# Placement of the tail buffers (last expert-pair output and second layer-norm gain and bias) inside the expert-weight ring

A Trainium2 kernel in raw Bass, reviewed for correctness before it was run.

## The reference

~~~python
import jax
import jax.numpy as jnp
from jax import lax
import numpy as np
D_MODEL = 2048
BATCH = 1
SEQ = 256
DEPTH = 1
HEAD_DIM = 128
NSA_HEADS = 8
NSA_KV_HEADS = 2
NSA_GROUP = NSA_HEADS // NSA_KV_HEADS
CMP_BLOCK = 32
CMP_STRIDE = 16
SEL_BLOCK = 64
N_SEL = 16
WINDOW = 512
SEL_QUERY_BLOCK = 64
FORCE_BONUS = 1e4
DSA_HEADS = 8
KV_LATENT = 256
IDX_HEADS = 4
IDX_DIM = 64
DSA_TOPK_MAX = 256
QUERY_BLOCK = 128
GMLP_GROUPS = 8
GMLP_GROUP_DIM = 128
GMLP_WIDTH = GMLP_GROUPS * GMLP_GROUP_DIM
GMLP_CHUNK = 128
N_BRANCHES = 3
BRANCH_WIDTH = D_MODEL // 2
KV_COLS = NSA_KV_HEADS * HEAD_DIM
IN_SPLITS = (NSA_HEADS * HEAD_DIM,
             KV_COLS, KV_COLS,
             KV_COLS, KV_COLS,
             KV_COLS, KV_COLS,
             NSA_HEADS * 3,
             DSA_HEADS * HEAD_DIM,
             KV_LATENT,
             IDX_HEADS * IDX_DIM,
             IDX_DIM,
             IDX_HEADS,
             2 * GMLP_WIDTH,
             N_BRANCHES * D_MODEL)
IN_COLS = sum(IN_SPLITS)
N_GROUPS = 4
EXPERTS_PER_GROUP = 4
N_EXPERTS = N_GROUPS * EXPERTS_PER_GROUP
EXPERT_TOPK = 2
D_EXPERT = 512
DEEPNORM_ALPHA = (2 * DEPTH) ** 0.25
DEEPNORM_BETA = (8 * DEPTH) ** -0.25
LN_EPS = 1e-5
NEG_BIG = -1e30
kernel_name = 'hybrid_nsa_dsa_gmlp_hmoe_deepnorm'
def _split_cols(h, sizes):
    out, start = [], 0
    for n in sizes:
        out.append(h[..., start:start + n])
        start += n
    return out
def _layer_norm(x, g, b):
    xf = x.astype(jnp.float32)
    mu = jnp.mean(xf, axis=-1, keepdims=True)
    var = jnp.mean(jnp.square(xf - mu), axis=-1, keepdims=True)
    return ((xf - mu) * lax.rsqrt(var + LN_EPS) * g + b).astype(x.dtype)
def _rms_norm(x, g):
    xf = x.astype(jnp.float32)
    return (xf * lax.rsqrt(jnp.mean(xf * xf, axis=-1, keepdims=True) + LN_EPS) * g).astype(x.dtype)
def _masked_softmax(s, valid):
    s = jnp.where(valid, s.astype(jnp.float32), NEG_BIG)
    p = jax.nn.softmax(s, axis=-1)
    return jnp.where(valid, p, 0.0)
def _alibi_slopes(n_heads):
    return 2.0 ** (-8.0 * jnp.arange(1, n_heads + 1, dtype=jnp.float32) / n_heads)
def _nsa_mixer(q, k_cmp, v_cmp, k_slc, v_slc, k_win, v_win, gates, cmp_w1, cmp_w2, cmp_pe, slopes):
    B, S = q.shape[:2]
    scale = HEAD_DIM ** -0.5
    slopes_g = slopes.reshape(NSA_KV_HEADS, NSA_GROUP)
    t_pos = jnp.arange(S)
    n_cmp = (S - CMP_BLOCK) // CMP_STRIDE + 1
    blk_idx = jnp.arange(n_cmp)[:, None] * CMP_STRIDE + jnp.arange(CMP_BLOCK)[None, :]
    def compress(x, w1, w2, pe):
        xb = x[:, blk_idx] + pe[None, None, :, None, :]
        xb = jnp.moveaxis(xb, 3, 2).reshape(B, n_cmp, NSA_KV_HEADS, CMP_BLOCK * HEAD_DIM)
        return jax.nn.gelu(xb @ w1) @ w2
    kc = compress(k_cmp, cmp_w1[0], cmp_w2[0], cmp_pe[0])
    vc = compress(v_cmp, cmp_w1[1], cmp_w2[1], cmp_pe[1])
    cmp_start = jnp.arange(n_cmp) * CMP_STRIDE
    dist_c = (t_pos[:, None] - (cmp_start + CMP_BLOCK - 1)[None, :]).astype(jnp.float32)
    s_c = jnp.einsum('bthgd,bihd->bhgti', q, kc) * scale - slopes_g[:, :, None, None] * dist_c
    p_c = _masked_softmax(s_c, dist_c >= 0)
    o_cmp = jnp.einsum('bhgti,bihd->bthgd', p_c.astype(q.dtype), vc)
    n_slc = S // SEL_BLOCK
    slc_start = jnp.arange(n_slc) * SEL_BLOCK
    overlap = ((cmp_start[:, None] < slc_start[None, :] + SEL_BLOCK)
               & (cmp_start[:, None] + CMP_BLOCK > slc_start[None, :])).astype(jnp.float32)
    imp = jnp.einsum('bhgti,ij->bhtj', p_c, overlap)
    cur = t_pos // SEL_BLOCK
    j = jnp.arange(n_slc)[None, :]
    blk_valid = j <= cur[:, None]
    forced = (j == 0) | (j == cur[:, None]) | (j == cur[:, None] - 1)
    imp = jnp.where(blk_valid, imp + jnp.where(forced, FORCE_BONUS, 0.0), NEG_BIG)
    n_sel = min(N_SEL, n_slc)
    _, sel = lax.top_k(imp, n_sel)
    ks = k_slc.reshape(B, n_slc, SEL_BLOCK, NSA_KV_HEADS, HEAD_DIM).transpose(0, 3, 1, 2, 4)
    vs = v_slc.reshape(B, n_slc, SEL_BLOCK, NSA_KV_HEADS, HEAD_DIM).transpose(0, 3, 1, 2, 4)
    qb_len = SEL_QUERY_BLOCK
    nqb = S // qb_len
    q_blocks = q.reshape(B, nqb, qb_len, NSA_KV_HEADS, NSA_GROUP, HEAD_DIM).swapaxes(0, 1)
    sel_blocks = sel.reshape(B, NSA_KV_HEADS, nqb, qb_len, n_sel).transpose(2, 0, 1, 3, 4)
    b_ix = jnp.arange(B)[:, None, None, None]
    h_ix = jnp.arange(NSA_KV_HEADS)[None, :, None, None]
    n_keys = n_sel * SEL_BLOCK
    def sel_attend(args):
        qb, sb, start = args
        kg = ks[b_ix, h_ix, sb]
        vg = vs[b_ix, h_ix, sb]
        t = start + jnp.arange(qb_len)
        s_pos = sb[..., None] * SEL_BLOCK + jnp.arange(SEL_BLOCK)
        dist = (t[None, None, :, None, None] - s_pos).astype(jnp.float32)
        s = (jnp.einsum('bqhgd,bhqnld->bhgqnl', qb, kg) * scale
             - slopes_g[None, :, :, None, None, None] * dist[:, :, None])
        p = _masked_softmax(s.reshape(B, NSA_KV_HEADS, NSA_GROUP, qb_len, n_keys),
                            (dist >= 0).reshape(B, NSA_KV_HEADS, 1, qb_len, n_keys))
        return jnp.einsum('bhgqk,bhqkd->bqhgd', p.astype(qb.dtype),
                          vg.reshape(B, NSA_KV_HEADS, qb_len, n_keys, HEAD_DIM))
    o_slc = lax.map(sel_attend, (q_blocks, sel_blocks, jnp.arange(nqb) * qb_len))
    o_slc = o_slc.swapaxes(0, 1).reshape(B, S, NSA_KV_HEADS, NSA_GROUP, HEAD_DIM)
    nwb = S // QUERY_BLOCK
    span = WINDOW + QUERY_BLOCK
    kp = jnp.pad(k_win, ((0, 0), (WINDOW, 0), (0, 0), (0, 0)))
    vp = jnp.pad(v_win, ((0, 0), (WINDOW, 0), (0, 0), (0, 0)))
    win_idx = jnp.arange(nwb)[:, None] * QUERY_BLOCK + jnp.arange(span)[None, :]
    kw = kp[:, win_idx]
    vw = vp[:, win_idx]
    t_w = jnp.arange(nwb)[:, None] * QUERY_BLOCK + jnp.arange(QUERY_BLOCK)[None, :]
    s_w = win_idx - WINDOW
    dist_w = t_w[:, :, None] - s_w[:, None, :]
    valid_w = (dist_w >= 0) & (dist_w < WINDOW) & (s_w[:, None, :] >= 0)
    qw = q.reshape(B, nwb, QUERY_BLOCK, NSA_KV_HEADS, NSA_GROUP, HEAD_DIM)
    s = (jnp.einsum('bnqhgd,bnkhd->bhgnqk', qw, kw) * scale
         - slopes_g[:, :, None, None, None] * dist_w.astype(jnp.float32))
    p = _masked_softmax(s, valid_w)
    o_win = jnp.einsum('bhgnqk,bnkhd->bnqhgd', p.astype(q.dtype), vw)
    o_win = o_win.reshape(B, S, NSA_KV_HEADS, NSA_GROUP, HEAD_DIM)
    g = jax.nn.sigmoid(gates.astype(jnp.float32)).astype(q.dtype).reshape(B, S, NSA_KV_HEADS, NSA_GROUP, 3)
    o = g[..., 0:1] * o_cmp + g[..., 1:2] * o_slc + g[..., 2:3] * o_win
    return o.reshape(B, S, NSA_HEADS * HEAD_DIM)
def _dsa_mixer(q, c_kv, q_idx, k_idx, w_idx, w_uk, w_uv, kv_norm_g, slopes):
    B, S = q.shape[:2]
    c = _rms_norm(c_kv, kv_norm_g)
    q_lat = jnp.einsum('bthd,hcd->bthc', q, w_uk) * (HEAD_DIM ** -0.5)
    topk = min(DSA_TOPK_MAX, S // 4)
    nqb = S // QUERY_BLOCK
    s_pos = jnp.arange(S)
    def blk(a):
        return a.reshape((B, nqb, QUERY_BLOCK) + a.shape[2:]).swapaxes(0, 1)
    def attend(args):
        ql, qi, wi, start = args
        t = start + jnp.arange(QUERY_BLOCK)
        rel = jax.nn.relu(jnp.einsum('bqhd,bsd->bqhs', qi, k_idx))
        score = jnp.einsum('bqhs,bqh->bqs', rel, wi).astype(jnp.float32)
        score = jnp.where(s_pos[None, None, :] <= t[None, :, None], score, -jnp.inf)
        _, sel = lax.top_k(score, topk)
        cg = jax.vmap(lambda cb, ib: cb[ib])(c, sel)
        dist = (t[None, :, None] - sel).astype(jnp.float32)
        logits = (jnp.einsum('bqhc,bqkc->bhqk', ql, cg)
                  - slopes[None, :, None, None] * dist[:, None])
        p = _masked_softmax(logits, (dist >= 0)[:, None])
        return jnp.einsum('bhqk,bqkc->bqhc', p.astype(cg.dtype), cg)
    o_lat = lax.map(attend, (blk(q_lat), blk(q_idx), blk(w_idx), jnp.arange(nqb) * QUERY_BLOCK))
    o_lat = o_lat.swapaxes(0, 1).reshape(B, S, DSA_HEADS, KV_LATENT)
    o = jnp.einsum('bthc,hcd->bthd', o_lat, w_uv)
    return o.reshape(B, S, DSA_HEADS * HEAD_DIM)
def _gmlp_mixer(uv, ln_g, ln_b, w_s, b_s):
    B, S = uv.shape[:2]
    z = jax.nn.gelu(uv)
    u, v = z[..., :GMLP_WIDTH], z[..., GMLP_WIDTH:]
    v = _layer_norm(v, ln_g, ln_b)
    nc = S // GMLP_CHUNK
    v = v.reshape(B, nc, GMLP_CHUNK, GMLP_GROUPS, GMLP_GROUP_DIM)
    causal = jnp.tril(jnp.ones((GMLP_CHUNK, GMLP_CHUNK), dtype=bool))
    w = jnp.where(causal[None], w_s, 0.0).astype(v.dtype)
    mixed = jnp.einsum('gts,bcsgd->bctgd', w, v) + b_s.T[None, None, :, :, None]
    return u * mixed.reshape(B, S, GMLP_WIDTH)
def _hier_moe(x, wg_r, bg_r, we_r, be_r, w_gate, w_up, w_down):
    B, S, D = x.shape
    xt = x.reshape(B * S, D)
    n_tok = B * S
    group_prob = jax.nn.softmax((xt @ wg_r + bg_r).astype(jnp.float32), axis=-1)
    gp, gi = lax.top_k(group_prob, 1)
    exp_logits = (xt @ we_r + be_r).astype(jnp.float32).reshape(n_tok, N_GROUPS, EXPERTS_PER_GROUP)
    in_group = exp_logits[jnp.arange(n_tok), gi[:, 0]]
    top_logits, ei = lax.top_k(in_group, EXPERT_TOPK)
    weights = gp * jax.nn.softmax(top_logits, axis=-1)
    expert_id = gi * EXPERTS_PER_GROUP + ei
    combine = jnp.sum(jax.nn.one_hot(expert_id, N_EXPERTS, dtype=jnp.float32) * weights[..., None], axis=1)
    h = jax.nn.silu(jnp.einsum('td,edf->etf', xt, w_gate)) * jnp.einsum('td,edf->etf', xt, w_up)
    h = h * combine.T[:, :, None].astype(h.dtype)
    return jnp.einsum('etf,efd->td', h, w_down).reshape(B, S, D)
def setup_inputs(seed: int = 0) -> dict:
    key = jax.random.key(seed)
    ks = jax.random.split(key, 25)
    def nrm(k, shape, scale):
        return jax.random.normal(k, shape, jnp.float32) * scale
    L, D, W = DEPTH, D_MODEL, BRANCH_WIDTH
    return {
        'x': nrm(ks[0], (BATCH, SEQ, D), 1.0),
        'w_in': nrm(ks[1], (L, D, IN_COLS), D ** -0.5),
        'cmp_w1': nrm(ks[2], (L, 2, CMP_BLOCK * HEAD_DIM, HEAD_DIM), (CMP_BLOCK * HEAD_DIM) ** -0.5),
        'cmp_w2': nrm(ks[3], (L, 2, HEAD_DIM, HEAD_DIM), HEAD_DIM ** -0.5),
        'cmp_pe': nrm(ks[4], (L, 2, CMP_BLOCK, HEAD_DIM), 0.1),
        'w_uk': nrm(ks[5], (L, DSA_HEADS, KV_LATENT, HEAD_DIM), KV_LATENT ** -0.5),
        'w_uv': nrm(ks[6], (L, DSA_HEADS, KV_LATENT, HEAD_DIM), KV_LATENT ** -0.5),
        'kv_norm_g': 1.0 + nrm(ks[7], (L, KV_LATENT), 0.01),
        'gmlp_ln_g': 1.0 + nrm(ks[8], (L, GMLP_WIDTH), 0.01),
        'gmlp_ln_b': nrm(ks[9], (L, GMLP_WIDTH), 0.01),
        'gmlp_w_s': nrm(ks[10], (L, GMLP_GROUPS, GMLP_CHUNK, GMLP_CHUNK), GMLP_CHUNK ** -0.5),
        'gmlp_b_s': 1.0 + nrm(ks[11], (L, GMLP_GROUPS, GMLP_CHUNK), 0.1),
        'w_branch': nrm(ks[12], (L, N_BRANCHES, W, D), W ** -0.5 * DEEPNORM_BETA),
        'w_out': nrm(ks[13], (L, D, D), D ** -0.5 * DEEPNORM_BETA),
        'ln1_g': 1.0 + nrm(ks[14], (L, D), 0.01),
        'ln1_b': nrm(ks[15], (L, D), 0.01),
        'router_group_w': nrm(ks[16], (L, D, N_GROUPS), D ** -0.5),
        'router_group_b': nrm(ks[17], (L, N_GROUPS), 0.01),
        'router_expert_w': nrm(ks[18], (L, D, N_EXPERTS), D ** -0.5),
        'router_expert_b': nrm(ks[19], (L, N_EXPERTS), 0.01),
        'expert_w_gate': nrm(ks[20], (L, N_EXPERTS, D, D_EXPERT), D ** -0.5),
        'expert_w_up': nrm(ks[21], (L, N_EXPERTS, D, D_EXPERT), D ** -0.5 * DEEPNORM_BETA),
        'expert_w_down': nrm(ks[22], (L, N_EXPERTS, D_EXPERT, D), D_EXPERT ** -0.5 * DEEPNORM_BETA),
        'ln2_g': 1.0 + nrm(ks[23], (L, D), 0.01),
        'ln2_b': nrm(ks[24], (L, D), 0.01),
    }
def reference(x, w_in, cmp_w1, cmp_w2, cmp_pe, w_uk, w_uv, kv_norm_g, gmlp_ln_g, gmlp_ln_b,
              gmlp_w_s, gmlp_b_s, w_branch, w_out, ln1_g, ln1_b, router_group_w, router_group_b,
              router_expert_w, router_expert_b, expert_w_gate, expert_w_up, expert_w_down,
              ln2_g, ln2_b):
    B, S, D = x.shape
    slopes = _alibi_slopes(NSA_HEADS)
    for l in range(DEPTH):
        h = x @ w_in[l]
        (q_a, k_c, v_c, k_s, v_s, k_w, v_w, g_nsa, q_b, c_kv, q_idx, k_idx, w_idx,
         uv, g_merge) = _split_cols(h, IN_SPLITS)
        kv_shape = (B, S, NSA_KV_HEADS, HEAD_DIM)
        o_a = _nsa_mixer(q_a.reshape(B, S, NSA_KV_HEADS, NSA_GROUP, HEAD_DIM),
                         k_c.reshape(kv_shape), v_c.reshape(kv_shape),
                         k_s.reshape(kv_shape), v_s.reshape(kv_shape),
                         k_w.reshape(kv_shape), v_w.reshape(kv_shape),
                         g_nsa, cmp_w1[l], cmp_w2[l], cmp_pe[l], slopes)
        o_b = _dsa_mixer(q_b.reshape(B, S, DSA_HEADS, HEAD_DIM), c_kv,
                         q_idx.reshape(B, S, IDX_HEADS, IDX_DIM), k_idx, w_idx,
                         w_uk[l], w_uv[l], kv_norm_g[l], slopes)
        o_c = _gmlp_mixer(uv, gmlp_ln_g[l], gmlp_ln_b[l], gmlp_w_s[l], gmlp_b_s[l])
        branches = jnp.stack([o_a, o_b, o_c], axis=2)
        y = jnp.einsum('bsnw,nwd->bsnd', branches, w_branch[l])
        gates = jax.nn.sigmoid(g_merge.astype(jnp.float32)).astype(x.dtype).reshape(B, S, N_BRANCHES, D)
        mixed = jnp.sum(gates * y, axis=2) @ w_out[l]
        x = _layer_norm(DEEPNORM_ALPHA * x + mixed, ln1_g[l], ln1_b[l])
        ffn = _hier_moe(x, router_group_w[l], router_group_b[l], router_expert_w[l], router_expert_b[l],
                        expert_w_gate[l], expert_w_up[l], expert_w_down[l])
        x = _layer_norm(DEEPNORM_ALPHA * x + ffn, ln2_g[l], ln2_b[l])
    return x
_drawn_inputs = setup_inputs
def setup_inputs(seed=0):
    import zlib
    import numpy as np
    out = dict(_drawn_inputs(seed))
    spreads = {}
    factors = {'cmp_pe': 8.0,
     'kv_norm_g': 8.0,
     'gmlp_ln_g': 37.055,
     'gmlp_ln_b': 64.0,
     'gmlp_b_s': 4.917,
     'ln1_g': 5.121,
     'ln1_b': 5.001,
     'router_group_b': 8.0,
     'router_expert_b': 23.328,
     'ln2_g': 191.258,
     'ln2_b': 188.638}
    for name, (base, spread) in spreads.items():
        noise = np.random.default_rng([zlib.crc32(name.encode()), seed]).standard_normal(out[name].shape)
        drawn = base * np.exp(spread * noise) if base else spread * noise
        out[name] = jnp.asarray(drawn.astype(out[name].dtype))
    for name, factor in factors.items():
        out[name] = (out[name] * factor).astype(out[name].dtype)
    return out
~~~

## The kernel before

This version failed with a data race:

~~~text
RaceCondition: Single-core race (core 0)
WRITE(l2g_151) without proper synchronization with prior op WRITE(mraw7_139) that updates mlanded7 to 176, but this WRITE only waited on mlanded7 >= 160. Both are SDMA packets (numbered per (queue, engine) ring, over the whole run, in the order their producers registered them): prior is packets on HWDGE queue of SP (qSPDynamicHW) engines 0,1,2,3,4,5,6,7,8,9,10,11,12,13,14,15 (#341 on engine 0); current is packets on HWDGE queue of SP (qSPDynamicHW) engines 0,1,2,3,4,5,6,7,8,9,10,11,12,13,14,15 (#346 on engine 0): same ring (engine 0), but no packet from #341 up to (not including) #346 carries  [cut]
Prior Instruction I-1069 :  SP DMACopy wait:S[m_used]>=R[SP_tmp_1066] out=[dt.float32@mraw7_139_set:[[2048, 128], [1, 2048]]] in=[dt.float32@in_expert_w_down_dram_set+15990784:[[2048, 128], [1, 2048]]] queue=qSPDynamicHW mode=Copy oob_is_err=True cce_op=AluOpType.bypass single_packet=False ant_dge_precooked=True  update:S[mlanded7]+=16
Current Instruction I-1089 :  SP DMACopy wait:S[m_used]>=R[SP_tmp_1086] out=[dt.float32@l2g_151_set:[[2048, 128], [1, 2048]]] in=[dt.float32@in_ln2_g_dram_set:[[0, 128], [1, 2048]]] queue=qSPDynamicHW mode=Copy oob_is_err=True cce_op=AluOpType.bypass single_packet=False ant_dge_precooked=True  update:S[l2_in]+=16
~~~

Parts that the change does not touch are left out, as marked.

~~~python
from contextlib import ExitStack, contextmanager
import numpy as np
import concourse.bass as bass
from concourse import mybir
F32, F32R, I32 = mybir.dt.float32, mybir.dt.float32r, mybir.dt.int32
ALU, ACT, AX = mybir.AluOpType, mybir.ActivationFunctionType, mybir.AxisListType
P = 128
D = 2048
S = 256
T = S // P
KT = D // P
HEADS, KV, HD = 8, 2, 128
GROUP = HEADS // KV
CMP, STRIDE = 32, 16
NC = (S - CMP) // STRIDE + 1
LAT = 256
IH, ID = 4, 64
TOPK = min(256, S // 4)
GG = 8
W = 1024
NB = 3
NG, EG = 4, 4
NE = NG * EG
DE = 512
SLOTS = 64
PASSES = -(-S // SLOTS)
PAIRS = NE // 2
RC = 32
MRAW = 18
MU = 24
FIRST = PAIRS - 2
ALPHA = 2 ** 0.25
EPS = 1e-5
NEG = -1e30
TAKEN = -3e38
C_QA, C_KC, C_KS, C_KW, C_GN = 0, 1024, 1536, 2048, 2560
C_QB, C_CKV, C_QI, C_KI, C_UV, C_GM = 2584, 3608, 3864, 4120, 4188, 6236
LB = 4
NKI = ID + IH
NGN = HEADS * 3
NSM = NKI + NGN
UNIT = 2048
RAW, SPLIT = 6, 2
QUADS = KT // 4
class Chain:
    def __init__(self, eng, sem):
        self.eng, self.sem, self.n, self.off = eng, sem, 0, 0
    def link(self, ins):
        self.n += 1
        ins.then_inc(self.sem, 1)
        self.eng.wait_ge(self.sem, self.off + self.n)
    @contextmanager
    def loop(self, count, per):
        with self.eng.Fori(0, count) as i:
            n0, off0 = self.n, self.off
            self.off = off0 + i * per
            yield i
            assert self.n - n0 == per, (self.n - n0, per)
            self.off = off0
        self.n = n0 + per * count
def build(nc, A, out):
    offset = [1152]
    made = {}
    def at(name, off, shape, dt=F32):
        return nc.alloc_sbuf_tensor_at(name, shape, dt, offset=off)
    def sb(name, shape, dt=F32):
        size = -(-int(np.prod(shape[1:])) * 4 // 32) * 32
        off = offset[0]
        offset[0] += size
        assert offset[0] <= 229344, (name, offset[0])
        made[name] = off
        return at(name, off, shape, dt)
    with ExitStack() as ctx:
        def sem(name):
            return ctx.enter_context(nc.semaphore(name))
        w_in = A["w_in"][0]
        units = []
        def chunk_units(c0):
            for q in range(QUADS):
                src = w_in[q * 512:(q + 1) * 512, c0:c0 + 512].rearrange("(k p) n -> p k n", p=P)
                units.append((src, 4, 512))
        units.append((w_in[:, C_KI:C_KI + NKI].rearrange("(k p) n -> p k n", p=P), KT, NSM))
        chunks = {"small": (0, 0)}
        def chunk(name, c0):
            chunks[name] = (len(chunks), len(units))
            chunk_units(c0)
        chunk("ckv", C_CKV)
        chunk("kcvc", C_KC)
        chunk("slc", C_KS)
        w1u = len(units)
        for j in range(2):
            for q in range(2):
                src = A["cmp_w1"][0, j, q * 2048:(q + 1) * 2048, :].rearrange("(l p) m -> p l m", p=P)
                units.append((src, 16, P))
        chunk("win", C_KW)
        chunk("qa0", C_QA)
        chunk("qa1", C_QA + 512)
        chunk("v0", C_UV + W)
        chunk("v1", C_UV + W + 512)
        chunk("qb0", C_QB)
        chunk("qb1", C_QB + 512)
        chunk("u0", C_UV)
        chunk("u1", C_UV + 512)
        U0 = len(units)
        NCH = len(chunks)
        UB = QUADS + 2
        BR = [2, 0, 1]
        U1 = U0 + NB * 4 * UB
        assert UB % RAW == 0 and UB % SPLIT == 0
        def last(name):
            return chunks[name][1] + QUADS - 1
        raw = sb("raw", [P, RAW, UNIT])
        whi = sb("whi", [P, SPLIT, UNIT], F32R)
        wlo = sb("wlo", [P, SPLIT, UNIT], F32R)
        xhi = sb("xhi", [P, KT, S], F32R)
        xlo = sb("xlo", [P, KT, S], F32R)
        acc = sb("acc", [P, T, D])
        o1 = sb("o1", [P, 2, HEADS, S], F32R)
        o2 = sb("o2", [P, 2, HEADS, S], F32R)
        qaT = sb("qaT", [P, HEADS, S])
        qbT = sb("qbT", [P, HEADS, S])
        ksT, kwT = sb("ksT", [P, KV, S]), sb("kwT", [P, KV, S])
        vs, vw = sb("vs", [P, T, KV * HD]), sb("vw", [P, T, KV * HD])
        cT = sb("cT", [P, LAT // P, S])
        ident = sb("ident", [P, P])
        dist = sb("dist", [P, 3 * P])
        ddsa = sb("ddsa", [P, 3 * P])
        distc = sb("distc", [P, T, NC + 1])
        slopes = sb("slopes", [P, HEADS])
        rowok = sb("rowok", [P, 1])
        gall = sb("gall", [P, GROUP, 12])
        sm = sb("sm", [P, T, NSM])
        kcc = sb("kcc", [P, KV * NC + 2])
        vcc = sb("vcc", [P, KV, HD])
        qst = sb("qst", [P, 2, S])
        sP = sb("sP", [P, 4, 3 * P])
        sC = sb("sC", [P, 2, T, NC + 1])
        pT = sb("pT", [P, 4, 512])
        khT = sb("khT", [P, 2, S])
        vh = sb("vh", [P, 2, T, HD])
        wuk = sb("wuk", [P, 2, 2, HD])
        wuv = sb("wuv", [P, 2, 2, HD])
        sig = sb("sig", [P, T, 512])
        mx, rs = sb("mx", [P, 12]), sb("rs", [P, 12])
        bst, bag = sb("bst", [P, T, 4, 6]), sb("bag", [P, T, 2])
        rstd, ssq = sb("rstd", [P, T]), sb("ssq", [P, T])
        R, O1, O2 = made["acc"], made["o1"], made["o2"]
        xin = at("xin", R, [P, T, D])
        kcT, vcT = at("kcT", R, [P, KV, S]), at("vcT", R + 2048, [P, KV, S])
        XP = CMP * KV * NC
        xpk = at("xpk", R + 4096, [P, XP])
        xpkh = at("xpkh", R + 4096 + 4 * XP, [P, XP], F32R)
        xpkl = at("xpkl", R + 4096 + 8 * XP, [P, XP], F32R)
        xpv = at("xpv", O1, [P, XP])
        xpvh = at("xpvh", O1 + 4 * XP, [P, XP], F32R)
        xpvl = at("xpvl", O1 + 8 * XP, [P, XP], F32R)
        ws = at("ws", O1 + 12288, [P, GG, P])
        lng, lnb = at("lng", O1, [P, W]), at("lnb", O1 + 4096, [P, W])
        mixt = at("mixt", R, [P, GG, S])
        wsT = at("wsT", R + 8192, [P, GG, P])
        bsb = at("bsb", R + 12288, [P, GG, P])
        uT, vt = at("uT", O2, [P, GG, S]), at("vt", O2 + 8192, [P, T, W])
        w2 = at("w2", O2, [P, 2, HD])
        pein = at("pein", O2 + 1024, [2 * CMP, HD])
        peT = at("peT", O2 + 2048, [P, 2 * CMP])
        g1 = at("g1", O2 + 3072, [P, 2, 32])
        kvg = at("kvg", made["pT"], [P, LAT])
        ctm = at("ctm", made["pT"] + 1024, [P, T, LAT])
        junk = at("junk", made["pT"] + 3072, [P, LAT])
        qiT = at("qiT", made["sP"], [P, 2, S])
        kiT = at("kiT", made["sP"] + 2048, [P, S])
        smT = at("smT", made["pT"] + 7168, [P, S])
        cs = at("cs", made["wuk"], [P, 2, LB * P])
        score = at("score", made["sig"], [P, 3 * P])
        rel = at("rel", made["pT"] + 4096, [P, 2, 3 * P])
        top8 = at("top8", made["qst"], [P, T, 8])
        sgn = at("sgn", made["qst"] + 64, [P, T, NGN])
        mhi, mlo = at("mhi", O2, [P, KT, S], F32R), at("mlo", made["qaT"], [P, KT, S], F32R)
        xr = at("xr", made["xlo"], [P, T, D])
        xres3 = at("xres3", made["kwT"], [P, T, 512])
        out_acc = at("out_acc", O2, [P, T, D])
        assert made["wuv"] + 2048 == made["khT"] + 8192 and made["sP"] == made["qst"] + 2048
        l1g, l1b = at("l1g", made["khT"], [P, D]), at("l1b", made["qst"], [P, D])
        xT = at("xT", made["sig"], [P, 4, S])
        xg = at("xg", made["qaT"], [P, KT, 2 * SLOTS])
        yhi, ylo = at("yhi", made["qbT"], [P, 2, 512], F32R), at("ylo", made["qbT"] + 4096, [P, 2, 512], F32R)
        places = [O1, O1 + 8192, made["xhi"], made["xhi"] + 8192, made["acc"], made["acc"] + 8192]
        places += [made["raw"] + (U1 + 10 + j) % RAW * 8192 for j in range(RAW)]
        places += [made[name] + (U1 + 14 + j) % SPLIT * 8192 for j in range(SPLIT) for name in ("whi", "wlo")]
        places += [made["khT"], made["qst"]]
        assert len(places) == MRAW
        mraw = [at(f"mraw{j}", o, [P, UNIT]) for j, o in enumerate(places)]
        LOOP0, LAST0 = FIRST * MU % MRAW, (FIRST + 1) * MU % MRAW
        ysb = at("ysb", places[LAST0], [P, D])
        l2g, l2b = at("l2g", places[LAST0 + 1], [P, D]), at("l2b", places[LAST0 + 2], [P, D])
        small = [made["ksT"], made["pT"]]
        def carve(which, name, shape, dt=F32):
            off = small[which]
            small[which] += -(-int(np.prod(shape[1:])) * 4 // 32) * 32
            return at(name, off, shape, dt)
        hh, hT = carve(0, "hh", [P, DE]), carve(0, "hT", [P, DE // P, 2 * SLOTS])
        hot, cmb = carve(0, "hot", [P, T, 2 * SLOTS]), carve(0, "cmb", [P, T, 2 * SLOTS])
        bw = at("bw", made["ksT"], [P, KT, NG + NE])
        wsl, lgT = carve(0, "wsl", [P, S], F32R), carve(0, "lgT", [P, S])
        assert small[0] <= made["ksT"] + 8192
        before, ones = carve(1, "before", [P, P]), carve(1, "ones", [P, P])
        iota64, iota4 = carve(1, "iota64", [P, SLOTS]), carve(1, "iota4", [P, NG])
        wr, br = carve(1, "wr", [P, KT, RC]), carve(1, "br", [P, NG + NE])
        lg, ein = carve(1, "lg", [P, T, NG + NE]), carve(1, "ein", [P, T, NG + NE])
        oh1, oh2 = carve(1, "oh1", [P, T, NG + NE]), carve(1, "oh2", [P, T, NG + NE])
        top1, top2, tmin = (carve(1, n, [P, T, 1 + NG]) for n in ("top1", "top2", "tmin"))
        eg, ed4 = carve(1, "eg", [P, T, NG]), carve(1, "ed4", [P, T, NG])
        ed, gp, wt1, wt2 = (carve(1, n, [P, T]) for n in ("ed", "gp", "wt1", "wt2"))
        sel, comb, pos = (carve(1, n, [P, T, NE]) for n in ("sel", "comb", "pos"))
        cnt, runs = carve(1, "cnt", [P, PASSES]), carve(1, "runs", [P, 4], I32)
        warm, tot = carve(1, "warm", [P, 4]), carve(1, "tot", [P, T, NE])
        fold = carve(1, "fold", [P, NG + NE])
        sums, gbr = carve(1, "sums", [P, 2, NG + NE]), carve(1, "gbr", [P, 2, NG + NE])
        gb, gbT = at("gb", made["cT"], [2 * QUADS, 512]), carve(1, "gbT", [P, 2 * KT])
        wrg, wre = at("wrg", made["ddsa"], [P, KT, NG]), at("wre", made["dist"], [P, KT, NE])
        nmr = carve(1, "nmr", [P, T])
        wc = carve(1, "wc", [P, 2])
        assert small[1] <= made["pT"] + 8192
        main = [ctx.enter_context(nc.psum_tensor(f"main{j}", [P, 2, 512], F32)) for j in range(2)]
        att = ctx.enter_context(nc.psum_tensor("att", [P, 4, 512], F32))
        def sems(names):
            return (sem(n) for n in names.split())
        landed = [sem(f"landed{j}") for j in range(RAW)]
        hi_done, lo_done, unit_used = sems("hi_done lo_done unit_used")
        chunk_out = sem("chunk_out")
        step_free = sem("step_free")
        pch, ach, dch = sems("pch ach dch")
        x_in = [sem(f"x_in{q}") for q in range(QUADS)]
        x_ps, x_hi, x_lo, consts = sems("x_ps x_hi x_lo consts")
        gn_in, pe_in, pe_ps, pe_out, w2_in, kvg_in, late_in = sems("gn_in pe_in pe_ps pe_out w2_in kvg_in late_in")
        ki_ps, ki_out, ix_ps, ix_sum, ix_mask = sems("ki_ps ki_out ix_ps ix_sum ix_mask")
        c_ssq, c_var, c_std, c_norm, c_ps, c_out = sems("c_ssq c_var c_std c_norm c_ps c_out")
        xp_sum, xp_hi, xp_lo, cs_out, g1_ps, g1_out, cc_ps, cc_out = sems("xp_sum xp_hi xp_lo cs_out g1_ps g1_out cc_ps cc_out")
        ws_in, ws_ps, ws_out, ws_ok, gsig = sems("ws_in ws_ps ws_out ws_ok gsig")
        v_var, v_std, v_nrm, v_ok, mix_ps, mix_u, oc_hi = sems("v_var v_std v_nrm v_ok mix_ps mix_u oc_hi")
        q_st, s_ps, s_max, s_exp, s_scaled = sems("q_st s_ps s_max s_exp s_scaled")
        p_ps, p_out, o_ps, o_hi, att_free = sems("p_ps p_out o_ps o_hi att_free")
        uk_in = [sem(f"uk_in{j}") for j in range(4)]
        kv_ps, kh_out, vh_out = sems("kv_ps kh_out vh_out")
        m_ps, m_hi, m_lo, xr_in, out_free = sems("m_ps m_hi m_lo xr_in out_free")
        l1_in, l1_var, l1_std, l1_mul, z_ok, acc_ok, gb_in, gb_ps, gb_out = sems(
            "l1_in l1_var l1_std l1_mul z_ok acc_ok gb_in gb_ps gb_out")
        wr_in, br_in, gw_ok, gs_ok, gs_ps, t_ps, t_out, lt_ps, lt_out, r_ps = sems(
            "wr_in br_in gw_ok gs_ok gs_ps t_ps t_out lt_ps lt_out r_ps")
        moe_const, pair_done, sel_ok, eg_in, eg_out, ed_in, ed_out, pos_ps, np_ok = sems(
            "moe_const pair_done sel_ok eg_in eg_out ed_in ed_out pos_ps np_ok")
        mlanded = [sem(f"mlanded{j}") for j in range(MRAW)]
        m_used, hot_ok, cmb_ok, xg_ps, xg_out, ws_t, wsl_out = sems("m_used hot_ok cmb_ok xg_ps xg_out ws_t wsl_out")
        silu_ok, h_ok, ht_ps, ht_out, y_ps, y_out, sc_ps, sc_free, y_hi, y_lo = sems("silu_ok h_ok ht_ps ht_out y_ps y_out sc_ps sc_free y_hi y_lo")
        l2_in, l2_var, l2_std, l2_mul, z2_ok, centred, out_ok, out_ok_p, out_done = sems(
            "l2_in l2_var l2_std l2_mul z2_ok centred out_ok out_ok_p out_done")
        def view(tensor, slot, k, n):
            return tensor[:, slot, 0:k * n].rearrange("p (k n) -> p k n", n=n)
        def expert_unit(r, pair):
            e = pair * 2 + r % 2
            if r < 4 * QUADS:
                q, name = r // 4, ("expert_w_gate", "expert_w_up")[r % 4 // 2]
                rows = A[name][0, bass.ds(e, 1), q * 512:(q + 1) * 512, :]
                return rows.rearrange("a (p k) f -> p a (k f)", p=P)
            kf = (r - 4 * QUADS) // 2
            return A["expert_w_down"][0, bass.ds(e, 1), kf * P:(kf + 1) * P, :].rearrange("a p d -> p a d")
        blocks = [(n // 4, slice(n % 4 * 512, (n % 4 + 1) * 512)) for n in range(4 * T)]
        POOL_OUT, DVE_OUT = blocks[:3], blocks[3:]
        def uses(j, base):
            return sum(1 for r in range(MU) if (base + r) % MRAW == j)
        def landed_value(r, m, turns):
            if m is not None:
                g = m * MU + r
                return g % MRAW, 16 * (g // MRAW + 1)
            base = LOOP0 if turns[0] == "loop" else LAST0
            j = (base + r) % MRAW
            static = sum(1 for g in range(FIRST * MU) if g % MRAW == j)
            return j, 16 * (static + sum(1 for e in range(r + 1) if (base + e) % MRAW == j)) + turns[1] * (16 * uses(j, LOOP0))
        def load_unit(sp, r, pair, j):
            sp.dma_start(mraw[j][:].unsqueeze(1), expert_unit(r, pair)).then_inc(mlanded[j], 16)
        def first_units(sp, some):
            for r in some:
                if r < 4:
                    sp.wait_ge(unit_used, U1)
                elif r < 6:
                    sp.wait_ge(m_ps, 8)
                elif r < 6 + RAW:
                    sp.wait_ge(lo_done, U1 + 11 + r - 6)
                elif r < 10 + RAW:
                    sp.wait_ge(unit_used, U1 + 4 * QUADS - 1 + (r - 6 - RAW) // 2)
                else:
                    sp.wait_ge(acc_ok, 1)
                load_unit(sp, r, 0, r)
        def moe_loads(sp):
            first_units(sp, range(6, MRAW))
            for g in range(MRAW, FIRST * MU):
                sp.wait_ge(m_used, g - MRAW + 1)
                load_unit(sp, g % MU, g // MU, g % MRAW)
            sp.wait_ge(np_ok, 1)
            turns = sp.value_load(runs[0:1, 0:1], min_val=1, max_val=1 + PAIRS * (PASSES - 1))
            with sp.Fori(0, turns) as m:
                sp.wait_ge(pair_done, m + 1)
                for r in range(MU):
                    sp.wait_ge(m_used, m * MU + FIRST * MU + r - MRAW + 1)
                    load_unit(sp, r, (m + FIRST) % PAIRS, (LOOP0 + r) % MRAW)
            for r in range(MU):
                sp.wait_ge(m_used, turns * MU + FIRST * MU + r - MRAW + 1)
                load_unit(sp, r, PAIRS - 1, (LAST0 + r) % MRAW)
            for j, (dst, name) in enumerate(((l2g, "ln2_g"), (l2b, "ln2_b"))):
                sp.wait_ge(m_used, turns * MU + FIRST * MU + MU - MRAW + 2 + j)
                sp.dma_start(dst[:], A[name].to_broadcast([P, D])).then_inc(l2_in, 16)
        def moe_pe(pe, residual_T, route):
            residual_T(3)
            route(3)
            pe.wait_ge(lt_out, 1)
            for t in range(T):
                ins = pe.matmul(main[0][:, 1, t * 32:t * 32 + NG + NE], lgT[:, t * P:(t + 1) * P], fold[:],
                                start=(t == 0), stop=True, skip_group_check=True)
            ins.then_inc(r_ps, 1)
            pe.wait_ge(sel_ok, 1)
            pe.wait_ge(moe_const, 2)
            r_ = main[1][:, 0, :]
            flat = sel[:].rearrange("p t e -> p (t e)")
            pe.matmul(r_[:, 0:T * NE], before[:], flat, start=True, stop=True, skip_group_check=True)
            pe.matmul(r_[:, T * NE:2 * T * NE], ones[:], flat, start=False, stop=True,
                      skip_group_check=True).then_inc(pos_ps, 1)
            pe.wait_ge(np_ok, 1)
            pe.wait_ge(z_ok, T)
            def gather(q):
                for k in range(4 * q, 4 * q + 4):
                    for t in range(T):
                        ins = pe.matmul(att[:, q, k % 4 * P:(k % 4 + 1) * P], xr[:, t, k * P:(k + 1) * P], hot[:, t, :],
                                        start=(k % 4 == 0 and t == 0), stop=(t == 1), skip_group_check=True)
                ins.then_inc(xg_ps, 1)
            def scatter(c, before):
                pe.wait_ge(y_lo, before * 4 + c + 1)
                for t in range(T):
                    n = 2 * c + t
                    if n >= 2:
                        pe.wait_ge(sc_free, before * 8 + n)
                    rows = wsl[:, t * P:(t + 1) * P]
                    pe.matmul(main[1][:, n % 2, :], rows, yhi[:, c % 2, :], start=True, stop=False)
                    pe.matmul(main[1][:, n % 2, :], rows, ylo[:, c % 2, :], start=False, stop=True).then_inc(sc_ps, 1)
            def step(m, turns=None):
                fixed = m if turns is None else None
                def unit(r):
                    j, value = landed_value(r, fixed, turns)
                    return mraw[j], mlanded[j], value
                def gate_up(q):
                    pe.wait_ge(xg_out, 1 + q + m * 4)
                    for w in range(2):
                        for a in range(2):
                            _, landed_, value = unit(4 * q + 2 * w + a)
                            pe.wait_ge(landed_, value)
                        for kk in range(4):
                            k = 4 * q + kk
                            for a in range(2):
                                src = unit(4 * q + 2 * w + a)[0]
                                half = slice(a * SLOTS, (a + 1) * SLOTS)
                                ins = pe.matmul(main[0][half, w, :], xg[:, k, half], src[:, kk * DE:(kk + 1) * DE],
                                                start=(k == 0), stop=(k == KT - 1))
                                if kk == 3:
                                    ins.then_inc(m_used, 1)
                def put(c):
                    if fixed != 0:
                        scatter(c, m - 1)
                pe.wait_ge(hot_ok, 1 + m)
                put(0)
                gather(0)
                put(1)
                gather(1)
                put(2)
                gate_up(0)
                put(3)
                gather(2)
                gate_up(1)
                gather(3)
                pe.wait_ge(cmb_ok, 1 + m)
                pe.wait_ge(sc_free, 1 + m * 8)
                for t in range(T):
                    pe.transpose(main[1][:, 1, t * P:(t + 1) * P], hot[:, t, :], ident[:])
                for t in range(T):
                    ins = pe.matmul(main[1][:, 1, S:S + 2], cmb[:, t, :], ones[:, 0:2], start=(t == 0), stop=(t == 1),
                                    skip_group_check=True)
                ins.then_inc(ws_t, 1)
                gate_up(2)
                gate_up(3)
                for j in range(2):
                    pe.wait_ge(h_ok, 1 + j + m * 2)
                    if j == 1:
                        pe.wait_ge(wsl_out, 1 + m)
                    for f in range(2):
                        ins = pe.transpose(main[1][:, j, f * P:(f + 1) * P], hh[:, (2 * j + f) * P:(2 * j + f + 1) * P],
                                           ident[:])
                    ins.then_inc(ht_ps, 1)
# ... lines 396 to 419 left out
            for n, (t, cols) in enumerate(blocks):
                if t == 0:
                    pe.wait_ge(y_out, 1 + n)
                if n >= 2:
                    pe.wait_ge(sc_free, turns * 8 + FIRST * 8 + n)
                pe.matmul(main[1][:, n % 2, :], wsl[:, t * P:(t + 1) * P].bitcast(F32), ysb[:, cols],
                          start=True, stop=True).then_inc(sc_ps, 1)
        def act_tail(act, copy_T):
# ... lines 428 to 444 left out
            def pair_step(m, final):
# ... lines 446 to 453 left out
                act.activation(wc[:], main[1][:, 1, S:S + 2], ACT.Copy).then_inc(wsl_out, 1)
                act.wait_ge(m_used, 4 * QUADS + m * MU)
                for j in range(2):
                    cols = slice(j * 256, (j + 1) * 256)
# ... lines 458 to 462 left out
                for c in range(4):
                    if c < 3:
                        act.wait_ge(y_ps, 1 + c + m * 3)
                    else:
                        act.wait_ge(m_used, MU + m * MU)
                    if final:
                        act.activation(ysb[:, c * 512:(c + 1) * 512], att[:, c, :], ACT.Copy).then_inc(y_out, 1)
                    else:
                        if c >= 2:
# ... lines 472 to 497 left out
        def dve_moe(dve, ch):
# ... lines 499 to 654 left out
            def second(n):
                t, cols = DVE_OUT[n]
                dve.wait_ge(centred, n + 1)
                dve.scalar_tensor_tensor(out_acc[:, t, cols], out_acc[:, t, cols], rstd[:, t:t + 1], l2b[:, cols], ALU.mult,
                                         ALU.add).then_inc(out_ok, 1)
            for n, (t, cols) in enumerate(DVE_OUT):
                dve.scalar_tensor_tensor(out_acc[:, t, cols], out_acc[:, t, cols], bag[:, t, 0:1], l2g[:, cols], ALU.subtract,
                                         ALU.mult).then_inc(centred, 1)
                if n == 1:
# ... lines 664 to 773 left out
        def _(pool):
# ... lines 775 to 826 left out
            for n, (t, cols) in enumerate(POOL_OUT):
                pool.wait_ge(z2_ok, n + 1)
                ch.link(pool.tensor_tensor(out_acc[:, t, cols], out_acc[:, t, cols], l2g[:, cols], ALU.mult))
                pool.tensor_tensor(out_acc[:, t, cols], out_acc[:, t, cols], l2b[:, cols], ALU.add).then_inc(out_ok_p, 1)
        N_CONST = 1 + 2 * T + HEADS + 1
        @block.tensor
# ... lines 833 to 1596 left out
_INS = ["x", "w_in", "cmp_w1", "cmp_w2", "cmp_pe", "w_uk", "w_uv", "kv_norm_g", "gmlp_ln_g", "gmlp_ln_b", "gmlp_w_s",
        "gmlp_b_s", "w_branch", "w_out", "ln1_g", "ln1_b", "router_group_w", "router_group_b", "router_expert_w",
        "router_expert_b", "expert_w_gate", "expert_w_up", "expert_w_down", "ln2_g", "ln2_b"]
def kernel(**inputs):
# ... lines 1601 to 1606 left out
    for name in _INS:
        a = _np.ascontiguousarray(inputs[name])
        arrays[f"in_{name}_dram"] = a
        args[name] = nc.dram_tensor(f"in_{name}_dram", a.shape, _mybir.dt.from_np(a.dtype), kind="ExternalInput").ap()
    out = nc.dram_tensor("out_dram", (1, S, D), _mybir.dt.float32, kind="ExternalOutput").ap()
# ... lines 1612 to 1615 left out
~~~

## The change

The expert-weight ring has 18 slots of 8 KiB per partition and each expert pair streams 24 units through it. In the last pair, some slots are no longer needed once their only unit has been consumed. The change puts `ysb`, `l2g` and `l2b` into the three slots that follow the last loaded unit in ring order, so the existing `m_used` waits in `moe_loads` describe exactly the units that must be finished.

~~~diff
--- before.py
+++ after.py
@@ -190,10 +190,10 @@
         places += [made["khT"], made["qst"]]
         assert len(places) == MRAW
         mraw = [at(f"mraw{j}", o, [P, UNIT]) for j, o in enumerate(places)]
         LOOP0, LAST0 = FIRST * MU % MRAW, (FIRST + 1) * MU % MRAW
-        ysb = at("ysb", places[LAST0], [P, D])
-        l2g, l2b = at("l2g", places[LAST0 + 1], [P, D]), at("l2b", places[LAST0 + 2], [P, D])
+        spare = [places[(LAST0 + MU - MRAW + j) % MRAW] for j in range(3)]
+        ysb, l2g, l2b = (at(name, o, [P, D]) for name, o in zip(("ysb", "l2g", "l2b"), spare))
         small = [made["ksT"], made["pT"]]
         def carve(which, name, shape, dt=F32):
             off = small[which]
             small[which] += -(-int(np.prod(shape[1:])) * 4 // 32) * 32
~~~

## The check

The check is the build for the chip, then a run in the instruction-level simulator with its race detector on. The run must end, and the outputs must be finite and agree with the reference within bounds. The ways it can end:

A. it passes
B. a data race: two accesses to the same memory (SBUF, PSUM or DRAM) that nothing orders, a PSUM bank conflict among them
C. a semaphore race: a wait that different increments can meet, or an increment or clear that is not ordered with a wait and can change what the wait sees
D. deadlock or hang: instructions wait on each other for ever, whether the build finds the cycle, the simulator stops, or the run times out
E. NaN or inf turns up in an output or on the way
F. wrong values: finite, but they differ from the reference by more than the check allows
G. a read of memory that was never written or still holds another tile's data, or an access out of bounds
H. the build refuses the kernel: no space, an operand or instruction that the hardware rules do not allow, or a check of the builder such as low-precision accumulation
I. the chip stops the program with an error

## The review, before the run

**Ring arithmetic.** `FIRST` = 6, `MU` = 24 and `MRAW` = 18, so `LOOP0` = 144 % 18 = 0 and `LAST0` = 168 % 18 = 6. In the last pair, unit r sits in slot (6 + r) % 18. Slots 6 to 11 are used twice, by r = 0..5 and again by r = 18..23. Slots 12 to 17 and 0 to 5 are used once.

The old places were slots 6, 7 and 8, whose second users are r = 18, 19 and 20. This explains the report. Slot 7 gets 8 static loads, one in the single loop turn and two in the last pair, so `mlanded7` ends at 11 × 16 = 176 while the chain had only seen 160.

The new `spare` uses (6 + 24 - 18 + j) % 18, which is slots 12, 13 and 14. Their only last-pair users are r = 6, 7 and 8.

**`l2g` and `l2b` loads (SP).** The wait is `turns * MU + FIRST * MU + MU - MRAW + 2 + j`, which is the last pair's base + 8 + j.
- In `gate_up`, PE increments `m_used` once per unit, in the order 4q + 2w + a, on that unit's kk = 3 matmul.
- Base + 8 means r = 7 is consumed, so slot 13 is free. Base + 9 means r = 8 is consumed, so slot 14 is free.
- PE waited on `mlanded13` and `mlanded14` at their last-pair values before those matmuls. The old weight DMA is therefore ordered before the new one through PE and `m_used`, not through the shared SP ring. The Trainium skill's page "DMA: Bandwidth & Descriptors" says that the ring alone would not order them.
- Unit 23 goes to slot 11, so no later load touches slots 12 to 14.

**`ysb` (ACT writes, PE reads).** ACT writes chunk c after `act.wait_ge(y_ps, 1 + c + m * 3)`, or after `m_used` reaches `MU + m * MU` for c = 3. Both come from PE work after `gate_up`, so the read of r = 6 in slot 12 is over. The down units r = 16..23 occupy slots 4 to 11, so an early chunk write cannot overwrite weights still in use. The final matmuls wait with `pe.wait_ge(y_out, 1 + n)` for the four t = 0 blocks. The t = 1 blocks reuse the same chunks.

**Overlay.** Places 12, 13 and 14 are one slot each of `whi`, `wlo` and `whi`, 8192 bytes. `[P, D]` in fp32 is also 8192 bytes. Every overlay is allocated in the part that is shown, and none of `hh`, `xg`, `xr`, `yhi`, `out_acc` or the carved tensors lies in `whi` or `wlo`. The f32r type of the underlying tensor does not matter, because each overlay is its own F32 tensor.

**Hand-over into the last pair.** Unit r replaces loop unit r + 6 in the same slot. The wait base + r - 17 equals the loop trip's base + r + 7, which is exactly that unit's completion. Inside the loop, successive trips restart at slot 0 although 24 % 18 = 6. There the `pair_done` wait must carry the order. The change does not touch it, and the earlier report implies one turn.

**Deadlock.** Units 0 to 8 of the last pair depend on neither `l2g` nor `l2b`, and all 24 loads are issued first with lower waits. No cycle appears.

**Semaphores and PSUM.** Counts and increments are unchanged. `m_used` is advanced by PE in every place shown. The final scatter waits `turns * 8 + FIRST * 8 + n`, the same form as `scatter`. It alternates `main[1]` banks as before.

**Numerics and build.** Only addresses move. The comprehension and the three-way unpacking are valid, and the names are unchanged.

**Least trust.** The tail after the `l2g` load deserves the least trust, because the earlier run stopped there. The consumers' `l2_in` waits sit in omitted lines, and two DMAs share that semaphore, so a consumer must wait for 32. Nothing in the change alters those waits.

A 0.83, B 0.07, C 0.02, D 0.02, E 0.01, F 0.03, G 0.01, H 0.01, I 0.00

Forecast: A

## The result

The version passed the check.

## Why

**Why the old places raced.** `FIRST` = 6, `MU` = 24 and `MRAW` = 18 give `LOOP0` = 0 and `LAST0` = 6. In the last pair, slots 6 to 11 are used twice, by units 0 to 5 and again by units 18 to 23. The old `l2g` lay in slot 7, whose second user is unit 19, while its wait covered only units 0 to 7.

The failed run confirms this. Its prior write starts at element 15990784 of `expert_w_down`, which is 15.25 × 1048576. That is expert 15, row block 1, and so unit r = 16 + 2·1 + 1 = 19. By `landed_value`, `mlanded7` is 16 × (8 + turns + 1) at unit 1 and one step more at unit 19. With one turn these are 160 and 176, the two numbers reported.

**`l2g` and `l2b` now.** `spare` starts at (6 + 24 − 18) % 18 = 12, so the tensors lie in slots 12, 13 and 14. In the last pair these hold only units 6, 7 and 8. The wait `turns * MU + FIRST * MU + MU - MRAW + 2 + j` is the last pair's base + 8 for `l2g` and base + 9 for `l2b`.

`gate_up` increments `m_used` once per unit, in rising r, on the matmul with `if kk == 3:`. Base + 8 therefore means that unit 7 has been read, and base + 9 that unit 8 has. Before those matmuls PE ran `pe.wait_ge(landed_, value)`. The semaphore chain thus orders the weight DMA, the PE read and the new DMA. Sharing the SP ring plays no part.

**`ysb`.** Slot 12 last held unit 6. Before any write of `ysb`, ACT runs `act.wait_ge(m_used, 4 * QUADS + m * MU)`, which puts all 16 gate and up units behind it. PE reads `ysb` after `pe.wait_ge(y_out, 1 + n)` for the t = 0 blocks, and the t = 1 blocks read the same four chunks.

**Progress.** SP issues all 24 weight loads first. The last of them waits for base + 6, and units 0 to 8 need neither `l2g` nor `l2b`, so the two waits before those loads, which the change leaves as they were, close no cycle.

**Slips that would break it (not run).** With `+ 1` in place of `+ 2`, `l2g` would wait only for unit 6 while unit 7 could still be in use. Without `+ j`, `l2b` would not cover unit 8. Starting `spare` one slot later without changing the waits would leave each load one unit short.

**What is not settled.** The failed run had one turn. Whether the passing run took more is not printed. On a second trip the ring restarts at slot 0, and the `m_used` wait for r = 0 covers only units 0 to 6 of the trip before, although unit 18 was the slot's last user. `sp.wait_ge(pair_done, m + 1)` must close that gap, and its increment is not printed. The lines that wait on `l2_in` are not printed either. The failed run stopped at `l2g`, so it does not show whether the old `ysb` or `l2b` would also have raced.

## On a chip

No run on a chip is shown. The Trainium skill's page "DMA: Bandwidth & Descriptors" says that one queue does not order the writes of two DMAs and that an intermediate count on a shared semaphore does not tell which bytes have landed; the printed code meets the first point through `m_used`, but the `l2_in` waits that decide the second for `l2g` and `l2b` are not printed.

## The review in hindsight

The forecast was right. The deciding step was to list the last users of each slot, "Their only last-pair users are r = 6, 7 and 8", and to set them against the wait: "Base + 8 means r = 7 is consumed, so slot 13 is free." The same listing explained the old report, since slot 7 has unit 19 as a second user.

There was one real weakness, in the paragraph on `ysb`. The review rested on `y_ps` and wrote "Both come from PE work after `gate_up`", although the lines that increment `y_ps` are left out. The printed wait `act.wait_ge(m_used, 4 * QUADS + m * MU)`, which comes earlier in `pair_step`, proves the order without them.

"The earlier report implies one turn" is correct: 16 × (8 + 1 + 2) = 176.

## What to carry to other kernels

When a buffer is laid over slots of a ring, list every unit that lands in those slots up to the end of the kernel, and compare the last one with the value the new writer waits for. If the number of units in a pass is not a multiple of the number of slots, some slots are used one time more than others in the last pass, and a wait can be right for the less used slots and too early for the others. Order the old DMA and the new one through the reader's completion count, because the Trainium skill's page "DMA: Bandwidth & Descriptors" says that a shared queue does not do it.
